# A change to a kernel

A Trainium2 kernel in Tile. Each change is traced through the code before it is run; then its result is given, and at the end why.

## The inputs

From the reference program:

~~~python
D_MODEL = 1024
BATCH = 1
SEQ = 512
DEPTH = 2
HEAD_DIM = 64
PLE_DIM = 256
D_FF = 4 * D_MODEL
EPS = 1e-6
GDN_WIDTH = D_MODEL // 4
GDN_HEADS = GDN_WIDTH // HEAD_DIM
CONV_WIDTH = 4
GDN_CHUNK = 64
MLSTM_WIDTH = D_MODEL // 4
MLSTM_HEADS = MLSTM_WIDTH // HEAD_DIM
MLSTM_CHUNK = 64
GATE_SOFTCAP = 15.0
SWA_WIDTH = D_MODEL - GDN_WIDTH - MLSTM_WIDTH
SWA_Q_HEADS = SWA_WIDTH // HEAD_DIM
SWA_KV_HEADS = SWA_Q_HEADS // 4
SWA_GROUP = SWA_Q_HEADS // SWA_KV_HEADS
SWA_WINDOW = 128
SWA_BLOCK = 128
ROPE_THETA = 500000.0
ROPE_DIM = HEAD_DIM // 4
MIX_WIDTH = GDN_WIDTH + MLSTM_WIDTH + SWA_WIDTH
IN_SPLITS = (
    GDN_WIDTH, GDN_WIDTH, GDN_WIDTH, GDN_WIDTH, GDN_HEADS, GDN_HEADS,
    MLSTM_WIDTH, MLSTM_WIDTH, MLSTM_WIDTH, MLSTM_WIDTH, MLSTM_HEADS, MLSTM_HEADS,
    SWA_WIDTH, SWA_KV_HEADS * HEAD_DIM, SWA_KV_HEADS * HEAD_DIM,
)
IN_COLS = sum(IN_SPLITS)
kernel_name = 'hybrid_gdn_mlstm_swa_trunk'
~~~

The reference program's inputs, by name, type and shape:

~~~text
x: float32 [1, 512, 1024]
p: float32 [2, 1, 512, 256]
positions: int32 [1, 512]
w_in: float32 [2, 1024, 2832]
conv_w: float32 [2, 4, 768]
gdn_a_log: float32 [2, 4]
gdn_dt_bias: float32 [2, 4]
gdn_norm: float32 [2, 64]
mlstm_i_bias: float32 [2, 4]
mlstm_f_bias: float32 [2, 4]
mlstm_norm: float32 [2, 256]
attn_sinks: float32 [2, 8]
w_out: float32 [2, 1024, 1024]
norm_mix: float32 [2, 1024]
norm_mlp: float32 [2, 1024]
w_up: float32 [2, 1024, 4096]
w_down: float32 [2, 4096, 1024]
norm_ple: float32 [2, 1024]
w_ple_gate: float32 [2, 1024, 1024]
w_ple_proj: float32 [2, 256, 1024]
norm_final: float32 [1024]
~~~

## The kernel

This version passes the check below. Parts that the changes do not touch are left out, as marked.

~~~python
from contextlib import ExitStack
import numpy as np
import concourse.bass as bass
import concourse.tile as tile
from concourse import mybir
from concourse._compat import with_exitstack
F32 = mybir.dt.float32
F32R = mybir.dt.float32r
I32 = mybir.dt.int32
U8 = mybir.dt.uint8
ACTF = mybir.ActivationFunctionType
ALU = mybir.AluOpType
AX = mybir.AxisListType
PSUM = bass.MemoryType.PSUM
DRAM = bass.MemoryType.DRAM
T = 512
D = 1024
L = 2
NB = 4
EPS = 1e-6
BIG = 1e30
NU = 22
MAGIC = float(0x5F3759DF)
ROUND = 12582912.0
C_ID = 0
C_ZM = 128
C_PM = 256
C_PD = 384
C_ML = 512
C_MG = 640
C_ONE = 768
C_IND = 896
C_SC = 898
C_N = 912
S_CONV = 0
S_GMIX = 24
S_GMLP = 32
S_GPLE = 40
S_GDN = 48
S_MLN = 49
S_SINK = 51
S_BIAS = 59
S_ALOG = 75
S_N = 79
@with_exitstack
def trunk(ctx, tc, xT, pT, pos, wfm, wtm, consts, negi, smalls, gfin, out, dbg=None, depth=L):
    nc = tc.nc
    V, A, G, PE = nc.vector, nc.scalar, nc.gpsimd, nc.tensor
    cp = ctx.enter_context(tc.tile_pool(name="cp", bufs=1))
    wp = ctx.enter_context(tc.tile_pool(name="wp", bufs=1))
    xs = ctx.enter_context(tc.tile_pool(name="xs", bufs=1))
    tp = ctx.enter_context(tc.tile_pool(name="tp", bufs=1))
    dp = ctx.enter_context(tc.tile_pool(name="dp", bufs=2, space=DRAM))
    pp = ctx.enter_context(tc.tile_pool(name="pp", bufs=1, space=PSUM))
    def mm_tile(name="mm"):
        return pp.tile([128, 512], F32, tag="mm", name=name, bufs=2)
    def ps_tile(shape, name):
        return pp.tile(shape, F32, tag="pg", name=name, bufs=3)
    def pa_tile(shape, name):
        return pp.tile(shape, F32, tag="pa", name=name, bufs=3)
    def f(ap):
        return ap.bitcast(F32)
    def dump(name, ap):
        if dbg is not None and name in dbg:
            nc.sync.dma_start(out=dbg[name], in_=ap)
    cst = cp.tile([128, C_N], F32, name="cst")
    nc.sync.dma_start(out=cst, in_=consts)
    ident = cst[:, C_ID:C_ID + 128]
    zm = cst[:, C_ZM:C_ZM + 128]
    pm = cst[:, C_PM:C_PM + 128]
    pd = cst[:, C_PD:C_PD + 128]
    ml = cst[:, C_ML:C_ML + 128]
    mg = cst[:, C_MG:C_MG + 128]
    ones = cst[:, C_ONE:C_ONE + 128]
    ind = cst[:, C_IND:C_IND + 2]
    sc = cst[:, C_SC:C_SC + 14]
    X = []
    for m in range(8):
        x_t = cp.tile([128, T], F32, tag="X", name="X", bufs=8)
        nc.sync.dma_start(out=x_t, in_=xT[m])
        X.append(x_t)
    sm = []
    for l in range(depth):
        s_t = cp.tile([128, S_N], F32, name=f"sm{l}")
        nc.sync.dma_start(out=s_t, in_=smalls[l])
        sm.append(s_t)
    gf = cp.tile([128, 8], F32, name="gf")
    nc.sync.dma_start(out=gf, in_=gfin)
    lem = cp.tile([128, 4, 128], U8, name="lem")
    for h in range(4):
        V.scalar_tensor_tensor(lem[:, h, :], ident, 1.0, ml, ALU.add, ALU.subtract)
    NCH = wfm.shape[1]
    state = {"next": 0, "q": [], "cur": None, "pos": 0}
    total = depth * NCH
    def hp_(n=1500):
        return tc.high_priority(offset=n)
    def w_load(i):
        with hp_():
            return w_load_(i)
    def w_load_(i):
        raw = wp.tile([128, 1024], F32, tag="raw", name="raw", bufs=2)
        nc.sync.dma_start(out=raw, in_=wfm[i // NCH, i % NCH])
        hi = wp.tile([128, 1024], F32R, tag="whi", name="whi", bufs=2)
        A.activation(out=hi, in_=raw, func=ACTF.Copy)
        lo = wp.tile([128, 1024], F32R, tag="wlo", name="wlo", bufs=2)
        (G if i % NCH < 27 else V).tensor_tensor(lo, raw, f(hi), ALU.subtract)
        return hi, lo
    def w_ahead(n):
        while len(state["q"]) < n and state["next"] < total:
            state["q"].append(w_load(state["next"]))
            state["next"] += 1
    def w_next():
        if state["cur"] is None or state["pos"] == 8:
            w_ahead(2)
            state["cur"] = state["q"].pop(0)
            state["pos"] = 0
        p = state["pos"]
        state["pos"] += 1
        hi, lo = state["cur"]
        return hi[:, p * 128:(p + 1) * 128], lo[:, p * 128:(p + 1) * 128]
    def mm3(ps, acts, start, stop):
        n = len(acts)
        for k, (ah, al) in enumerate(acts):
            wh, wl = w_next()
            PE.matmul(out=ps, lhsT=wh, rhs=ah, start=start and k == 0, stop=False)
            PE.matmul(out=ps, lhsT=wh, rhs=al, start=False, stop=False)
            PE.matmul(out=ps, lhsT=wl, rhs=ah, start=False, stop=stop and k == n - 1)
    def rsqrt(y, x, shape, pool, tag):
        t = pool.tile(shape, F32, tag=tag + "w", name=tag + "w", bufs=2)
        V.tensor_scalar(t.bitcast(I32), x.bitcast(I32), 1, None, ALU.logical_shift_right)
        V.tensor_scalar(y.bitcast(I32), t.bitcast(I32), -1.0, MAGIC, ALU.mult, ALU.add)
        for _ in range(3):
            V.tensor_tensor(t, y, y, ALU.mult)
            V.scalar_tensor_tensor(t, t, -0.5, x, ALU.mult, ALU.mult)
            V.scalar_tensor_tensor(y, t, 1.5, y, ALU.add, ALU.mult)
    def split(src, pool, tag, nbufs, gain=None):
        hi = pool.tile([128, T], F32R, tag=tag, name=tag + "h", bufs=nbufs)
        lo = pool.tile([128, T], F32R, tag=tag, name=tag + "l", bufs=nbufs)
        if gain is None:
            A.activation(out=hi, in_=src, func=ACTF.Copy)
            V.tensor_tensor(lo, src, f(hi), ALU.subtract)
        else:
            A.activation(out=hi, in_=src, func=ACTF.Copy, scale=gain)
            V.scalar_tensor_tensor(lo, src, gain, f(hi), ALU.mult, ALU.subtract)
        return hi, lo
    class Norm:
        def __init__(self):
            self.acc = tp.tile([128, T], F32, tag="acc", name="acc", bufs=1)
            self.n = 0
        def add(self, m):
            if self.n == 0:
                A.activation(out=self.acc, in_=X[m], func=ACTF.Square)
            else:
                q = tp.tile([128, T], F32, tag="sq", name="sq", bufs=2)
                A.activation(out=q, in_=X[m], func=ACTF.Square)
                (G if self.n < 6 else V).tensor_tensor(self.acc, self.acc, q, ALU.add)
            self.n += 1
        def finish(self):
# ... lines 159 to 162 left out
            ms = tp.tile([128, NB], F32, tag="ms", name="ms", bufs=2)
            V.tensor_scalar(ms, ps, 1.0 / D, EPS, ALU.mult, ALU.add)
            rT = tp.tile([128, NB], F32, tag="rT", name="rT", bufs=2)
            rsqrt(rT, ms, [128, NB], tp, "rn")
            pr = ps_tile([128, T], "rb")
            for b in range(NB):
                PE.matmul(out=pr[:, b * 128:(b + 1) * 128], lhsT=rT[:, b:b + 1].broadcast_to([128, 128]), rhs=ident,
                          start=True, stop=True)
            R = tp.tile([128, T], F32, tag="R", name="R", bufs=1)
            A.activation(out=R, in_=pr, func=ACTF.Copy)
            ri = tp.tile([128, NB], F32, tag="ri", name="ri", bufs=2)
            V.tensor_tensor(ri, ms, rT, ALU.mult)
            return rT, ri, R
    rope_d = dp.tile([2, 128, T], F32, name="rope_d", bufs=1)
    def rope_tables(us):
        pi = us([128, T], "pi").bitcast(I32)
        nc.sync.dma_start(out=pi, in_=pos.broadcast_to([128, T]))
        ang = us([128, T], "ang")
        V.tensor_copy(ang, pi)
        V.tensor_scalar(ang, ang, sc[:, 0:1], None, ALU.mult)
        for dst, off in ((1, 0.0), (0, 0.25)):
            k = us([128, T], "k")
            V.tensor_scalar(k, ang, float(np.float32(1.0 / (2 * np.pi))), off, ALU.mult, ALU.add)
            V.tensor_scalar(k, k, ROUND, ROUND, ALU.add, ALU.subtract)
            r = us([128, T], "r")
            V.scalar_tensor_tensor(r, k, -PI2[0], ang, ALU.mult, ALU.add)
            for c in PI2[1:]:
                V.scalar_tensor_tensor(r, k, -c, r, ALU.mult, ALU.add)
            if off:
                V.tensor_scalar(r, r, float(np.float32(np.pi / 2)), None, ALU.add)
            V.tensor_scalar(r, r, PI_LO, -PI_LO, ALU.min, ALU.max)
            A.activation(out=k, in_=r, func=ACTF.Sin)
            if dst:
                V.tensor_scalar(k, k, sc[:, 1:2], None, ALU.mult)
            nc.sync.dma_start(out=rope_d[dst], in_=k)
            dump(("rope_c", "rope_s")[dst], k)
    xd = dp.tile([8, 128, T], F32, tag="xd", name="xd", bufs=1)
    XS = [None] * 8
    nrm = Norm()
    for m in range(8):
        XS[m] = split(X[m], xs, "xs", 18, sm[0][:, S_GMIX + m:S_GMIX + m + 1])
        nrm.add(m)
    for l in range(depth):
        s_l = sm[l]
        mix = ExitStack()
        mp = mix.enter_context(tc.tile_pool(name=f"mp{l}", bufs=1))
        def tt(shape, name, bufs=1, tag=None, dt=F32):
            return mp.tile(shape, dt, tag=tag or name, name=name, bufs=bufs)
        def us(shape, name):
            return mp.tile(shape, F32, tag="s", name=name, bufs=7)
        def ms_(shape, name):
            return mp.tile(shape, F32, tag="m", name=name, bufs=7)
        def zs_(shape, name):
            return mp.tile(shape, F32, tag="z", name=name, bufs=2)
        def ws(shape, name):
            return mp.tile(shape, F32, tag="w4", name=name, bufs=2)
        def g2(shape, name):
            return mp.tile(shape, F32, tag="g2", name=name, bufs=3)
        def xt(shape, name):
            return cp.tile(shape, F32, tag="X", name=name, bufs=8)
        def q4(name):
            return mp.tile([128, T], F32, tag="q4", name=name, bufs=4)
        rT, rI, R = nrm.finish()
        dump(f"R{l}", R)
        V65m = tt([128, NB, 4, 65], "V65m")
        V65s = tt([128, NB, 2, 65], "V65s")
        r2T = tt([128, NB], "r2T")
        V.tensor_tensor(r2T, rT, rT, ALU.mult)
        V.tensor_copy(V65m[:, :, :, 64], rT.unsqueeze(2).broadcast_to([128, NB, 4]))
        G.memset(V65s[:, :, :, 64:65], 1.0)
        Gt = tt([128, NB, 16], "Gt")
        pst = [(ps_tile if b < 2 else pa_tile)([128, 400], "tok") for b in range(NB)]
        for c in range(4):
            raw = wp.tile([128, 1024], F32, tag="raw", name="raw", bufs=2)
            nc.sync.dma_start(out=raw[:, 0:800], in_=wtm[l, c])
            hi = wp.tile([128, 1024], F32R, tag="whi", name="whi", bufs=2)
            A.activation(out=hi[:, 0:800], in_=raw[:, 0:800], func=ACTF.Copy)
            lo = wp.tile([128, 1024], F32R, tag="wlo", name="wlo", bufs=2)
            V.tensor_tensor(lo[:, 0:800], raw[:, 0:800], f(hi[:, 0:800]), ALU.subtract)
            for kk in range(2):
                k = 2 * c + kk
                xh, xl = XS[k]
                wh, wl = hi[:, kk * 400:kk * 400 + 400], lo[:, kk * 400:kk * 400 + 400]
                for b in range(NB):
                    bs = slice(b * 128, (b + 1) * 128)
                    PE.matmul(out=pst[b], lhsT=xh[:, bs], rhs=wh, start=k == 0, stop=False)
                    PE.matmul(out=pst[b], lhsT=xh[:, bs], rhs=wl, start=False, stop=False)
                    PE.matmul(out=pst[b], lhsT=xl[:, bs], rhs=wh, start=False, stop=k == 7)
        for b in range(NB):
            r_b = rT[:, b:b + 1]
            V.tensor_scalar(Gt[:, b, :], pst[b][:, 384:400], r_b, None, ALU.mult)
            A.activation(out=V65m[:, b, :, 0:64], in_=pst[b][:, 0:256].rearrange("p (h d) -> p h d", h=4),
                         func=ACTF.Copy, scale=r2T[:, b:b + 1])
            A.activation(out=V65s[:, b, :, 0:64], in_=pst[b][:, 256:384].rearrange("p (h d) -> p h d", h=2),
                         func=ACTF.Copy, scale=r_b)
        V.tensor_tensor(Gt, Gt, s_l[:, S_BIAS:S_BIAS + 16].unsqueeze(1).broadcast_to([128, NB, 16]), ALU.add)
        beta = tt([128, NB, 4], "beta")
        A.activation(out=beta, in_=Gt[:, :, 0:4], func=ACTF.Tanh, scale=0.5)
        V.tensor_scalar(beta, beta, 0.5, 0.5, ALU.mult, ALU.add)
        cap = tt([128, NB, 8], "cap")
        A.activation(out=cap, in_=Gt[:, :, 8:16], func=ACTF.Tanh, scale=1.0 / 15.0)
# ... lines 264 to 271 left out
        A.activation(out=z8, in_=z8, func=ACTF.Exp, scale=-1.0)
# ... lines 273 to 285 left out
        A.activation(out=cvec[:, 0:4], in_=s_l[:, S_ALOG:S_ALOG + 4], func=ACTF.Exp)
# ... lines 287 to 300 left out
        A.activation(out=igr, in_=prB, func=ACTF.Copy)
# ... lines 302 to 311 left out
        scr = dp.tile([8, T], F32, tag="scr", name="scr")
# ... lines 313 to 327 left out
        def proj():
            ps = mm_tile("proj")
            mm3(ps, XS, True, True)
            return ps
        eg = tt([128, NB, 4], "eg")
        A.activation(out=eg, in_=gcc, func=ACTF.Exp)
        egl = tt([128, NB, 4], "egl")
        A.activation(out=egl, in_=col[:, 2, :, 0:4], func=ACTF.Exp)
        ekd = tt([128, NB, 4], "ekd")
        V.tensor_tensor(ekd, col[:, 2, :, 0:4], gcc, ALU.subtract)
        A.activation(out=ekd, in_=ekd, func=ACTF.Exp)
        qT, kT, vT = [], [], []
        pss = ps_tile([128, NB, 2, 4], "pss")
        for i in range(6):
            ps = proj()
            raw = us([128, 3 + T], "craw")
            G.memset(raw[:, 0:3], 0.0)
            V.tensor_tensor(raw[:, 3:3 + T], ps, R, ALU.mult)
            c_t = us([128, T], "cc")
            w0 = S_CONV + i * 4
            V.tensor_scalar(c_t, raw[:, 0:T], s_l[:, w0:w0 + 1], None, ALU.mult)
            for j in range(1, 4):
                V.scalar_tensor_tensor(c_t, raw[:, j:j + T], s_l[:, w0 + j:w0 + j + 1], c_t, ALU.mult, ALU.add)
            th = us([128, T], "th")
            A.activation(out=th, in_=c_t, func=ACTF.Tanh, scale=0.5)
            nm = ("qT", "kT", "vT")[i // 2]
            o_t = us([128, T], "vT") if i >= 4 else tt([128, T], f"{nm}{i % 2}")
            V.scalar_tensor_tensor(o_t, th, 1.0, c_t, ALU.add, ALU.mult)
            (qT, kT, vT)[i // 2].append(o_t)
            if i < 4:
                sq = us([128, T], "sqq")
                A.activation(out=sq, in_=o_t, func=ACTF.Square)
                t2 = i % 2
                for b in range(NB):
                    PE.matmul(out=pss[:, b, i // 2, 2 * t2:2 * t2 + 2], lhsT=sq[:, b * 128:(b + 1) * 128], rhs=ind,
                              start=True, stop=True)
        ssq = tt([128, NB, 2, 4], "ssq")
        V.tensor_scalar(ssq, pss, 4 * EPS, None, ALU.add)
        sk_ = ssq[:, :, 1, :]
        rk = tt([128, NB, 4], "rk")
        skc = tt([128, NB, 4], "skc")
        V.tensor_copy(skc, sk_)
        rsqrt(rk, skc, [128, NB, 4], mp, "rk")
        cv = tt([128, NB, 4], "cv")
        V.scalar_tensor_tensor(cv, rk, 0.5, beta, ALU.mult, ALU.mult)
        cA = tt([128, NB, 4], "cA")
        V.tensor_tensor(cA, rk, rk, ALU.mult)
        V.tensor_tensor(cA, cA, beta, ALU.mult)
        cS = tt([128, NB, 4], "cS")
        V.scalar_tensor_tensor(cS, cA, -1.0, eg, ALU.mult, ALU.mult)
        fq = tt([128, NB, 4], "fq")
        V.tensor_scalar(fq, ssq[:, :, 0, :], 64 * EPS, None, ALU.mult)
        kd = [tt([128, 4, 64], "kd", bufs=2) for _ in range(NB)]
        vb = [tt([128, 4, 64], f"vb{b}") for b in range(NB)]
        for src, dst, scl in ((kT, kd, ekd), (vT, vb, cv)):
            for b in range(NB):
                pt = ps_tile([128, 4, 64], "pt")
                for t2 in range(2):
                    PE.transpose(pt[:, 2 * t2:2 * t2 + 2, :].rearrange("p a d -> p (a d)"),
                                 src[t2][:, b * 128:(b + 1) * 128], ident)
                V.tensor_tensor(dst[b], pt, scl[:, b, :].unsqueeze(2).broadcast_to([128, 4, 64]), ALU.mult)
        At, PT = [], []
        Ab = ws([128, 32, 32], "Ab")
        scA = dp.tile([16, 4, 32, 32], F32, tag="scA", name="scA")
        scX = dp.tile([16, 4, 32, 32], F32, tag="scX", name="scX")
        for b in range(NB):
            gr = ms_([128, 4, 128], "gr")
            nc.sync.dma_start(out=gr, in_=scr[0:4, b * 128:(b + 1) * 128].unsqueeze(0).broadcast_to([128, 4, 128]))
            es = xt([128, 4, 128], f"At{b}")
            et = tt([128, 4, 128], f"PT{b}")
            G.affine_select(es, gr, [[0, 4], [-1, 128]], ALU.is_gt, BIG, base=0, channel_multiplier=1)
            G.affine_select(gr, gr, [[0, 4], [1, 128]], ALU.is_ge, -BIG, base=0, channel_multiplier=-1)
            for h in range(4):
                o = 2 * (h % 2) + h // 2
                A.activation(out=es[:, h, :], in_=es[:, h, :], func=ACTF.Exp, scale=-1.0, bias=gcc[:, b, h:h + 1])
                A.activation(out=et[:, o, :], in_=gr[:, h, :], func=ACTF.Exp, bias=ngc[:, b, h:h + 1])
            bs = slice(b * 128, (b + 1) * 128)
            a_t, p_t = es, et
            pe_ = [ps_tile([128, 2, 2, 128], "pkq") for _ in range(2)]
            for t2 in range(2):
                for e in range(2):
                    hs = slice(64 * e, 64 * e + 64)
                    PE.matmul(out=pe_[e][:, 0, t2, :], lhsT=kT[t2][hs, bs], rhs=kT[t2][hs, bs], start=True, stop=True)
                for e in range(2):
                    hs = slice(64 * e, 64 * e + 64)
                    PE.matmul(out=pe_[e][:, 1, t2, :], lhsT=kT[t2][hs, bs], rhs=qT[t2][hs, bs], start=True, stop=True)
            for h in range(4):
                V.scalar_tensor_tensor(a_t[:, h, :], pe_[h % 2][:, 0, h // 2, :], cA[:, b, h:h + 1], es[:, h, :],
                                       ALU.mult, ALU.mult)
            for e in range(2):
                V.tensor_tensor(p_t[:, 2 * e:2 * e + 2, :], pe_[e][:, 1], et[:, 2 * e:2 * e + 2, :], ALU.mult)
            At.append(a_t)
            PT.append(p_t)
            for q in range(4):
                qs = slice(32 * q, 32 * q + 32)
                nc.sync.dma_start(out=scA[b * 4:b * 4 + 4, q].rearrange("h i j -> i h j"), in_=a_t[qs, :, qs])
        for hf in range(2):
# ... lines 425 to 434 left out
        XB = g2([128, 16, 32], "XB")
# ... lines 436 to 439 left out
        YB = g2([128, 16, 32], "YB")
        V.transpose(YB.rearrange("p u c -> p (u c)"), XB.rearrange("p u c -> p (u c)"))
        Y = tt([128, 16, 128], "Y")
        G.memset(Y, 0.0)
        for q in range(4):
            qs = slice(32 * q, 32 * q + 32)
            A.activation(out=Y[qs, :, qs], in_=YB[qs], func=ACTF.Copy)
        X64 = ws([64, 16, 64], "X64")
        G.memset(X64, 0.0)
        A.activation(out=X64[0:32, :, 0:32], in_=XB[0:32], func=ACTF.Copy)
        A.activation(out=X64[32:64, :, 32:64], in_=XB[32:64], func=ACTF.Copy)
        t2p = ps_tile([128, 16, 32], "t2p")
        t2s = g2([128, 16, 32], "t2s")
        y1p = ps_tile([128, 16, 32], "y1p")
        x1p = ps_tile([64, 16, 32], "x1p")
        for p in range(2):
            lo_, hi_ = slice(64 * p, 64 * p + 32), slice(64 * p + 32, 64 * p + 64)
            for u in range(16):
                PE.matmul(out=t2p[lo_, u, :], lhsT=At[u // 4][hi_, u % 4, lo_], rhs=YB[hi_, u, :], start=True, stop=True)
            V.tensor_copy(t2s[lo_], t2p[lo_])
        for p in range(2):
            lo_, hi_ = slice(64 * p, 64 * p + 32), slice(64 * p + 32, 64 * p + 64)
            for u in range(16):
                PE.matmul(out=y1p[lo_, u, :], lhsT=XB[lo_, u, :], rhs=t2s[lo_, u, :], start=True, stop=True)
            V.tensor_scalar(Y[lo_, :, hi_], y1p[lo_], -1.0, None, ALU.mult)
        for u in range(16):
            PE.matmul(out=x1p[32:64, u, :], lhsT=t2s[0:32, u, :], rhs=XB[0:32, u, :], start=True, stop=True)
        V.tensor_scalar(X64[32:64, :, 0:32], x1p[32:64], -1.0, None, ALU.mult)
        T2b = ws([64, 16, 64], "T2b")
        for g8 in range(2):
            units = range(8 * g8, 8 * g8 + 8)
            t2q = ps_tile([64, 8, 64], "t2q")
            for u in units:
                PE.matmul(out=t2q[:, u % 8, :], lhsT=At[u // 4][64:128, u % 4, 0:64], rhs=Y[64:128, u, 64:128],
                          start=True, stop=True)
            A.activation(out=T2b[:, 8 * g8:8 * g8 + 8, :], in_=t2q, func=ACTF.Copy)
            y2q = ps_tile([64, 8, 64], "y2q")
            for u in units:
                PE.matmul(out=y2q[:, u % 8, :], lhsT=X64[:, u, :], rhs=T2b[:, u, :], start=True, stop=True)
            V.tensor_scalar(Y[0:64, 8 * g8:8 * g8 + 8, 64:128], y2q, -1.0, None, ALU.mult)
        dump(f"Y{l}", Y)
        On = ws([128, NB, 4, 64], "On")
        S_prev = None
        pyt = []
        for b in range(NB):
            bs = slice(b * 128, (b + 1) * 128)
            if b == 0:
                r_t = vb[0]
            else:
                pks = [ps_tile([128, 2, 2, 64], "pks") for _ in range(2)]
                for w in range(2):
                    for t2 in range(2):
                        for e in range(2):
                            hs = slice(64 * e, 64 * e + 64)
                            PE.matmul(out=pks[e][:, w, t2, :], lhsT=(kT, qT)[w][t2][hs, bs], rhs=S_prev[hs, t2, :],
                                      start=True, stop=True)
                r_t = tt([128, 4, 64], "r_t", bufs=2)
                for h in range(4):
                    V.scalar_tensor_tensor(r_t[:, h, :], pks[h % 2][:, 0, h // 2, :], cS[:, b, h:h + 1], vb[b][:, h, :], ALU.mult, ALU.add)
            pv = ps_tile([128, 4, 64], "pv")
            for h in range(4):
                PE.matmul(out=pv[:, h, :], lhsT=Y[:, b * 4 + h, :], rhs=r_t[:, h, :], start=True, stop=True)
            vn = tt([128, 4, 64], "vn", bufs=2)
            A.activation(out=vn, in_=pv, func=ACTF.Copy)
            if b < NB - 1:
                psd = ps_tile([128, 2, 64], "psd")
                for h in range(4):
                    hs = slice(64 * (h % 2), 64 * (h % 2) + 64)
                    PE.matmul(out=psd[hs, h // 2, :], lhsT=kd[b][:, h, :], rhs=vn[:, h, :], start=True, stop=True)
                S_new = tt([128, 2, 64], "S", bufs=2)
                for h in range(4):
                    hs = slice(64 * (h % 2), 64 * (h % 2) + 64)
                    if b == 0:
                        V.tensor_copy(S_new[hs, h // 2, :], psd[hs, h // 2, :])
                    else:
                        V.scalar_tensor_tensor(S_new[hs, h // 2, :], S_prev[hs, h // 2, :], egl[hs, b, h:h + 1],
                                               psd[hs, h // 2, :], ALU.mult, ALU.add)
                S_prev = S_new
            po = ps_tile([128, 4, 64], "po")
            for h in range(4):
                PE.matmul(out=po[:, h, :], lhsT=PT[b][:, 2 * (h % 2) + h // 2, :], rhs=vn[:, h, :], start=True, stop=True)
            o_b = On[:, b]
            if b == 0:
                V.tensor_copy(o_b, po)
            else:
                for e in range(2):
                    V.tensor_tensor(o_b[:, e::2, :], pks[e][:, 1], eg[:, b, e::2].unsqueeze(2).broadcast_to([128, 2, 64]),
                                    ALU.mult)
                V.tensor_tensor(o_b, o_b, po, ALU.add)
            sqo = tt([128, 4, 64], "sqo", bufs=2)
            A.activation(out=sqo, in_=o_b, func=ACTF.Square)
            so = tt([128, 4], "so", bufs=2)
            V.tensor_reduce(so, sqo, AX.X, ALU.add)
            V.scalar_tensor_tensor(so, so, 1.0 / 64.0, fq[:, b, :], ALU.mult, ALU.add)
            ro = tt([128, 4], "ro", bufs=2)
            rsqrt(ro, so, [128, 4], mp, "ro")
            V.tensor_tensor(o_b, o_b, ro.unsqueeze(2).broadcast_to([128, 4, 64]), ALU.mult)
        dump(f"On{l}", On)
        mqT, mkT = [], []
        for i in range(4):
            ps = proj()
            o_t = q4("mqk")
            with hp_():
                A.activation(out=o_t, in_=ps, func=ACTF.Copy)
            (mqT, mkT)[i // 2].append(o_t)
        cc = tt([128, NB, NB, 4], "mcc")
        for J in range(NB):
            V.tensor_tensor(cc[:, J, J, :], ig8[:, J, 0:4], col[:, 0, J, 4:8], ALU.subtract)
            for I in range(J + 1, NB):
                V.tensor_tensor(cc[:, J, I, :], cc[:, J, I - 1, :], col[:, 2, I - 1, 4:8], ALU.add)
        mfl = tt([128, NB, 4], "mfl")
        A.activation(out=mfl, in_=col[:, 1, :, 4:8], func=ACTF.Exp, scale=-1.0)
        V.scalar_tensor_tensor(mfl, mfl, 8.0, rI.unsqueeze(2).broadcast_to([128, NB, 4]), ALU.mult, ALU.mult)
        NM = [tt([128, NB, 2, 64], f"NM{i}") for i in range(2)]
        den = tt([128, NB, 4], "den")
        sso = tt([128, NB, 4], "sso")
        for h in range(4):
            hs = slice(64 * (h % 2), 64 * (h % 2) + 64)
            Mr = ms_([128, T], "Mr")
            nc.sync.dma_start(out=Mr, in_=scr[4 + h:5 + h, :].broadcast_to([128, T]))
            pnm = pa_tile([128, NB, 65], "pnm")
            PTm = []
            MrD = ms_([128, NB, 128], "MrD")
            G.affine_select(MrD, Mr.rearrange("p (b t) -> p b t", b=NB), [[0, NB], [1, 128]], ALU.is_ge, BIG, base=0,
                            channel_multiplier=-1)
            for J in range(NB):
                w = T - 128 * J
                e = ms_([128, T], "me")
                js = slice(128 * J, 128 * J + 128)
                A.activation(out=e[:, js], in_=MrD[:, J, :], func=ACTF.Exp, scale=-1.0, bias=cc[:, J, J, h:h + 1])
                for I in range(J + 1, NB):
# ... lines 571 to 588 left out
        den2 = den.rearrange("p b h -> p (b h)")
        V.scalar_tensor_tensor(dn, den2, -1.0, den2, ALU.mult, ALU.max)
        V.tensor_tensor(dn, dn, mfl.rearrange("p b h -> p (b h)"), ALU.max)
        V.tensor_tensor(dn, dn, dn, ALU.mult)
        V.tensor_scalar(dn, dn, EPS, None, ALU.mult)
        V.scalar_tensor_tensor(sso, sso, 1.0 / 64.0, dn, ALU.mult, ALU.add)
        rm_ = tt([128, 16], "rm_")
        rsqrt(rm_, sso, [128, 16], mp, "rm")
        rm4 = rm_.rearrange("p (b h) -> p b h", b=NB)
        for t2 in range(2):
            G.tensor_tensor(NM[t2], NM[t2], rm4[:, :, 2 * t2:2 * t2 + 2].unsqueeze(3).broadcast_to([128, NB, 2, 64]),
                            ALU.mult)
            if dbg and f"NM{l}" in dbg:
                for b in range(NB):
                    nc.sync.dma_start(out=dbg[f"NM{l}"][:, b, 2 * t2:2 * t2 + 2], in_=NM[t2][:, b])
        if l == 0:
            rope_tables(us)
        RC = us([128, T], "RC")
        nc.sync.dma_start(out=RC, in_=rope_d[0])
        G.tensor_tensor(RC, RC, R, ALU.mult)
        RS = us([128, T], "RS")
        nc.sync.dma_start(out=RS, in_=rope_d[1])
        G.tensor_tensor(RS, RS, R, ALU.mult)
        sqT = []
        def rope(dst):
            ps = proj()
            sh = us([128, T], "rsh")
            with hp_():
                V.stream_shuffle(sh, ps, SHUF)
                V.tensor_tensor(dst, ps, RC, ALU.mult)
            G.tensor_tensor(sh, sh, RS, ALU.mult)
            G.tensor_tensor(dst, dst, sh, ALU.add)
        for i in range(4):
            o_t = xt([128, T], "sq")
            rope(o_t)
            sqT.append(o_t)
        skT = tt([128, T], "skT")
        rope(skT)
        dump(f"skT{l}", skT)
        s8 = tt([128, 8], "s8")
        V.tensor_scalar(s8, s_l[:, S_SINK:S_SINK + 8], 8.0, None, ALU.mult)
        ys = [tt([128, 8, 64], f"ys{b}") for b in range(NB)]
        for b in range(NB):
            bs = slice(b * 128, (b + 1) * 128)
            pbs = slice(b * 128 - 128, b * 128)
            for kv in range(2):
                ks = slice(64 * kv, 64 * kv + 64)
                pcur = pa_tile([128, 4, 128], "pcur")
                for i in range(4):
                    PE.matmul(out=pcur[:, i, :], lhsT=sqT[i][ks, bs], rhs=skT[ks, bs], start=True, stop=True)
                rr = us([128, 4, 128], "srr")
                if b:
                    pprv = pa_tile([128, 4, 128], "pprv")
                    for i in range(4):
                        PE.matmul(out=pprv[:, i, :], lhsT=sqT[i][ks, bs], rhs=skT[ks, pbs], start=True, stop=True)
                    A.activation(out=rr, in_=pprv, func=ACTF.Copy)
                else:
                    G.memset(rr, -BIG)
                V.copy_predicated(rr, lem, pcur)
                mx = tt([128, 4], "smx", bufs=2)
                V.tensor_reduce(mx, rr, AX.X, ALU.max)
                V.tensor_tensor(mx, mx, s8[:, 4 * kv:4 * kv + 4], ALU.max)
                nm = tt([128, 4], "snm", bufs=2)
                V.tensor_scalar(nm, mx, -0.125, None, ALU.mult)
                for i in range(4):
                    A.activation(out=rr[:, i, :], in_=rr[:, i, :], func=ACTF.Exp, scale=0.125, bias=nm[:, i:i + 1])
                es_ = tt([128, 4], "ses", bufs=2)
                V.tensor_tensor(es_, s8[:, 4 * kv:4 * kv + 4], mx, ALU.subtract)
                A.activation(out=es_, in_=es_, func=ACTF.Exp, scale=0.125)
                ptr = pa_tile([128, 4, 128], "ptr")
                for i in range(4):
                    PE.transpose(ptr[:, i, :], rr[:, i, :], ident)
                pc_ = us([128, 4, 128], "spc")
                A.activation(out=pc_, in_=ptr, func=ACTF.Copy)
                if b:
                    pp_ = us([128, 4, 128], "spp")
                    G.affine_select(pp_, pc_, [[0, 4], [-1, 128]], ALU.is_gt, 0.0, base=0, channel_multiplier=1)
                G.affine_select(pc_, pc_, [[0, 4], [1, 128]], ALU.is_ge, 0.0, base=0, channel_multiplier=-1)
                pov = pa_tile([128, 4, 65], "pov")
                for i in range(4):
                    PE.matmul(out=pov[:, i, :], lhsT=pc_[:, i, :], rhs=V65s[:, b, kv, :], start=True, stop=b == 0)
                    if b:
                        PE.matmul(out=pov[:, i, :], lhsT=pp_[:, i, :], rhs=V65s[:, b - 1, kv, :], start=False, stop=True)
                V.tensor_tensor(es_, es_, pov[:, :, 64], ALU.add)
                V.reciprocal(es_, es_)
                V.tensor_tensor(ys[b][:, 4 * kv:4 * kv + 4, :], pov[:, :, 0:64],
                                es_.unsqueeze(2).broadcast_to([128, 4, 64]), ALU.mult)
        for b in range(NB if dbg and f"ys{l}" in dbg else 0):
            nc.sync.dma_start(out=dbg[f"ys{l}"][:, b], in_=ys[b])
        zs, os_ = [], []
        for i in range(4):
            ps = proj()
            u = zs_([128, T], "gu")
            with hp_():
                V.tensor_tensor(u, ps, R, ALU.mult)
            th = zs_([128, T], "th")
            A.activation(out=th, in_=u, func=ACTF.Tanh, scale=0.5)
            o_t = q4("zo")
            if i < 2:
                V.tensor_scalar(u, u, s_l[:, S_GDN:S_GDN + 1], None, ALU.mult)
                V.scalar_tensor_tensor(o_t, th, 1.0, u, ALU.add, ALU.mult)
                zs.append(o_t)
            else:
                V.tensor_scalar(o_t, th, 1.0, s_l[:, S_MLN + i - 2:S_MLN + i - 1], ALU.add, ALU.mult)
                os_.append(o_t)
        xsrc = xT if l == 0 else xd
        def out_group(ys_, last):
            for m in range(8):
                if not last:
                    X[m] = xt([128, T], "X")
                    nc.sync.dma_start(out=X[m], in_=xsrc[m])
                ps = mm_tile("outp")
                mm3(ps, ys_, True, True)
                with hp_():
                    V.tensor_tensor(X[m], X[m], ps, ALU.add)
                    if last:
                        last(m)
        yc = []
        for t2 in range(4):
            pt = pa_tile([128, T], "pty")
            for b in range(NB):
                PE.transpose(pt[:, b * 128:(b + 1) * 128],
                             ys[b][:, 2 * t2:2 * t2 + 2, :].rearrange("p a d -> p (a d)"), ident)
            yc.append(split(pt, xs, "xs", 18))
        yb = []
        for t2 in range(2):
            pt = pa_tile([128, T], "pty")
            for b in range(NB):
                PE.transpose(pt[:, b * 128:(b + 1) * 128], NM[t2][:, b].rearrange("p h d -> p (h d)"), ident)
# ... lines 718 to 722 left out
        for t2 in range(2):
# ... lines 724 to 730 left out
        XS = [None] * 8
        nrm = Norm()
        def fin_mlp(m):
            XS[m] = split(X[m], xs, "xs", 18, s_l[:, S_GMLP + m:S_GMLP + m + 1])
            nrm.add(m)
# ... lines 736 to 739 left out
        hp = mlp.enter_context(tc.tile_pool(name=f"hp{l}", bufs=1))
        HB = 38
        rT, rI, R = nrm.finish()
        XG = [None] * 8
        for g in range(4):
            hid = []
            for m in range(8):
                ps = mm_tile("up")
                mm3(ps, XS, True, True)
                a_t = hp.tile([128, T], F32, tag="ha", name="ha", bufs=2)
                V.scalar_tensor_tensor(a_t, ps, 0.0, R, ALU.max, ALU.mult)
                f_t = hp.tile([128, T], F32, tag="hf", name="hf", bufs=2)
# ... lines 752 to 763 left out
        praw = hp.tile([128, 2, T], F32, name="praw")
# ... lines 765 to 767 left out
        XS = [None] * 8
        nrm = Norm()
        for m in range(8):
# ... lines 771 to 774 left out
            u = hp.tile([128, T], F32, tag="ha", name="gu", bufs=2)
# ... lines 776 to 785 left out
    fp = ctx.enter_context(tc.tile_pool(name="fp", bufs=1))
    for m in range(8):
        o_t = fp.tile([128, T], F32, tag="fin", name="fin", bufs=8)
        V.scalar_tensor_tensor(o_t, X[m], gf[:, m:m + 1], R, ALU.mult, ALU.mult)
        nc.sync.dma_start(out=out[m], in_=o_t)
SHUF = [(i + 8 if i < 8 else i - 8) if i < 16 else i for i in range(32)]
def _split_2pi():
    rest = 2 * np.pi
    parts = []
    for bits in (6, 8, 10):
        e = np.floor(np.log2(rest)) + 1
        s = 2.0 ** (bits - e)
        c = np.floor(rest * s) / s
        parts.append(float(c))
        rest -= c
    parts.append(float(np.float32(rest)))
    return parts
PI2 = _split_2pi()
PI_LO = float(np.nextafter(np.float32(np.pi), np.float32(0)))
def const_arrays():
# ... lines 806 to 828 left out
    return cst, neg
def stationary(w, ks, ms):
    return [w[k * 128:(k + 1) * 128, m * 128:(m + 1) * 128] for m in ms for k in ks]
OFF = dict(gq=0, gk=256, gv=512, gz=768, gb=1024, ga=1028, mq=1032, mk=1288, mv=1544, mo=1800, mi=2056, mf=2060,
           sq=2064, sk=2576, sv=2704)
def pack(x, p, positions, w_in, conv_w, gdn_a_log, gdn_dt_bias, gdn_norm, mlstm_i_bias, mlstm_f_bias, mlstm_norm,
         attn_sinks, w_out, norm_mix, norm_mlp, w_up, w_down, norm_ple, w_ple_gate, w_ple_proj, norm_final):
    def a(v):
        return np.asarray(v)
# ... lines 838 to 841 left out
    for l in range(L):
# ... lines 843 to 850 left out
        for ks in ((4, 5, 6, 7, 2, 3), (0, 1)):
# ... lines 852 to 870 left out
        s[:, S_GDN] = np.tile(a(gdn_norm)[l], 2)
# ... lines 872 to 882 left out
NAMES = ["xT", "pT", "pos", "wfm", "wtm", "consts", "negi", "smalls", "gfin"]
def kernel(**inputs):
# ... lines 885 to 888 left out
    args = [nc.dram_tensor(n, arrays[n].shape, mybir.dt.from_np(arrays[n].dtype), kind="ExternalInput").ap()
            for n in NAMES]
    out = nc.dram_tensor("outT", (8, 128, T), F32, kind="ExternalOutput").ap()
# ... lines 892 to 898 left out
~~~

## The check

Each version is built for the chip and then run in the instruction-level simulator with its race detector on. The run must end, and the outputs must be finite and agree with the reference within bounds. A version can fail by a data race, a semaphore race, a deadlock, NaN or inf, wrong values, a read of memory that it has not written, or a refusal by the build. The simulator fills memory that was never written with NaN and refuses most reads of bytes that still belong to an earlier tile. Tile gives a tile its slot at its first write; tiles of one tag take their slots in the order in which the code first writes them, while other ready work may be reordered; a deadlock over slots is found when the kernel is built. The race detector takes semaphore waits and drains, with what follows from them, as order. Queue order serves between TensorE's matmuls and transposes, except in the row-tile case below; on another engine it does not order a compute instruction's write after an earlier compute instruction's read, whatever the distance. It also counts as data races, when nothing orders them, two engines on one PSUM bank and 32-partition quadrant, reads included; two matmuls from different row tiles of one tiling mode into one bank and quadrant; and two Pool instructions in which different Q7 cores both read or both write the same 16 partitions, the cores being counted from each operand's start partition. A wait on an engine's compute instruction covers its earlier compute instructions. Most reads of SBUF or PSUM bytes last written under another tensor's name are refused, padding included.

## Change 1, to the kernel above

~~~diff
--- before.py
+++ after.py
@@ -55,9 +55,9 @@
     def mm_tile(name="mm"):
         return pp.tile([128, 512], F32, tag="mm", name=name, bufs=2)
     def ps_tile(shape, name):
-        return pp.tile(shape, F32, tag="pg", name=name, bufs=3)
+        return pp.tile(shape, F32, tag="pg", name=name, bufs=2)
     def pa_tile(shape, name):
-        return pp.tile(shape, F32, tag="pa", name=name, bufs=3)
+        return pp.tile(shape, F32, tag="pa", name=name, bufs=4)
     def f(ap):
         return ap.bitcast(F32)
     def dump(name, ap):
@@ -209,9 +209,9 @@
         def tt(shape, name, bufs=1, tag=None, dt=F32):
             return mp.tile(shape, dt, tag=tag or name, name=name, bufs=bufs)
         def us(shape, name):
-            return mp.tile(shape, F32, tag="s", name=name, bufs=7)
+            return mp.tile(shape, F32, tag="s", name=name, bufs=5)
         def ms_(shape, name):
-            return mp.tile(shape, F32, tag="m", name=name, bufs=7)
+            return mp.tile(shape, F32, tag="m", name=name, bufs=6)
         def zs_(shape, name):
             return mp.tile(shape, F32, tag="z", name=name, bufs=2)
         def ws(shape, name):
@@ -377,15 +377,15 @@
         V.scalar_tensor_tensor(cS, cA, -1.0, eg, ALU.mult, ALU.mult)
         fq = tt([128, NB, 4], "fq")
         V.tensor_scalar(fq, ssq[:, :, 0, :], 64 * EPS, None, ALU.mult)
-        kd = [tt([128, 4, 64], "kd", bufs=2) for _ in range(NB)]
         vb = [tt([128, 4, 64], f"vb{b}") for b in range(NB)]
-        for src, dst, scl in ((kT, kd, ekd), (vT, vb, cv)):
-            for b in range(NB):
-                pt = ps_tile([128, 4, 64], "pt")
-                for t2 in range(2):
-                    PE.transpose(pt[:, 2 * t2:2 * t2 + 2, :].rearrange("p a d -> p (a d)"),
-                                 src[t2][:, b * 128:(b + 1) * 128], ident)
-                V.tensor_tensor(dst[b], pt, scl[:, b, :].unsqueeze(2).broadcast_to([128, 4, 64]), ALU.mult)
+        def token_major(src, dst, scl, b):
+            pt = ps_tile([128, 4, 64], "pt")
+            for t2 in range(2):
+                PE.transpose(pt[:, 2 * t2:2 * t2 + 2, :].rearrange("p a d -> p (a d)"),
+                             src[t2][:, b * 128:(b + 1) * 128], ident)
+            V.tensor_tensor(dst, pt, scl[:, b, :].unsqueeze(2).broadcast_to([128, 4, 64]), ALU.mult)
+        for b in range(NB):
+            token_major(vT, vb[b], cv, b)
         At, PT = [], []
         Ab = ws([128, 32, 32], "Ab")
         scA = dp.tile([16, 4, 32, 32], F32, tag="scA", name="scA")
@@ -479,23 +479,26 @@
             V.tensor_scalar(Y[0:64, 8 * g8:8 * g8 + 8, 64:128], y2q, -1.0, None, ALU.mult)
         dump(f"Y{l}", Y)
         On = ws([128, NB, 4, 64], "On")
-        S_prev = None
-        pyt = []
+        S2 = [tt([128, 2, 128], f"S{i}") for i in range(2)]
+        for i in range(2):
+            G.memset(S2[i], 0.0)
         for b in range(NB):
             bs = slice(b * 128, (b + 1) * 128)
             if b == 0:
                 r_t = vb[0]
             else:
-                pks = [ps_tile([128, 2, 2, 64], "pks") for _ in range(2)]
+                S_c = S2[b % 2]
+                pks = ps_tile([128, 2, 4, 64], "pks")
                 for w in range(2):
                     for t2 in range(2):
-                        for e in range(2):
-                            hs = slice(64 * e, 64 * e + 64)
-                            PE.matmul(out=pks[e][:, w, t2, :], lhsT=(kT, qT)[w][t2][hs, bs], rhs=S_prev[hs, t2, :],
-                                      start=True, stop=True)
+                        PE.matmul(out=pks[:, w, 2 * t2:2 * t2 + 2, :].rearrange("p a d -> p (a d)"),
+                                  lhsT=(kT, qT)[w][t2][:, bs], rhs=S_c[:, t2, :], start=True, stop=True)
                 r_t = tt([128, 4, 64], "r_t", bufs=2)
                 for h in range(4):
-                    V.scalar_tensor_tensor(r_t[:, h, :], pks[h % 2][:, 0, h // 2, :], cS[:, b, h:h + 1], vb[b][:, h, :], ALU.mult, ALU.add)
+                    V.scalar_tensor_tensor(r_t[:, h, :], pks[:, 0, h, :], cS[:, b, h:h + 1], vb[b][:, h, :], ALU.mult, ALU.add)
+            if b < NB - 1:
+                kd = tt([128, 4, 64], "kd", bufs=2)
+                token_major(kT, kd, ekd, b)
             pv = ps_tile([128, 4, 64], "pv")
             for h in range(4):
                 PE.matmul(out=pv[:, h, :], lhsT=Y[:, b * 4 + h, :], rhs=r_t[:, h, :], start=True, stop=True)
@@ -505,16 +508,15 @@
                 psd = ps_tile([128, 2, 64], "psd")
                 for h in range(4):
                     hs = slice(64 * (h % 2), 64 * (h % 2) + 64)
-                    PE.matmul(out=psd[hs, h // 2, :], lhsT=kd[b][:, h, :], rhs=vn[:, h, :], start=True, stop=True)
-                S_new = tt([128, 2, 64], "S", bufs=2)
+                    PE.matmul(out=psd[hs, h // 2, :], lhsT=kd[:, h, :], rhs=vn[:, h, :], start=True, stop=True)
+                S_n = S2[(b + 1) % 2]
                 for h in range(4):
                     hs = slice(64 * (h % 2), 64 * (h % 2) + 64)
                     if b == 0:
-                        V.tensor_copy(S_new[hs, h // 2, :], psd[hs, h // 2, :])
+                        V.tensor_copy(S_n[hs, h // 2, hs], psd[hs, h // 2, :])
                     else:
-                        V.scalar_tensor_tensor(S_new[hs, h // 2, :], S_prev[hs, h // 2, :], egl[hs, b, h:h + 1],
+                        V.scalar_tensor_tensor(S_n[hs, h // 2, hs], S_c[hs, h // 2, hs], egl[hs, b, h:h + 1],
                                                psd[hs, h // 2, :], ALU.mult, ALU.add)
-                S_prev = S_new
             po = ps_tile([128, 4, 64], "po")
             for h in range(4):
                 PE.matmul(out=po[:, h, :], lhsT=PT[b][:, 2 * (h % 2) + h // 2, :], rhs=vn[:, h, :], start=True, stop=True)
@@ -522,9 +524,7 @@
             if b == 0:
                 V.tensor_copy(o_b, po)
             else:
-                for e in range(2):
-                    V.tensor_tensor(o_b[:, e::2, :], pks[e][:, 1], eg[:, b, e::2].unsqueeze(2).broadcast_to([128, 2, 64]),
-                                    ALU.mult)
+                V.tensor_tensor(o_b, pks[:, 1], eg[:, b, :].unsqueeze(2).broadcast_to([128, 4, 64]), ALU.mult)
                 V.tensor_tensor(o_b, o_b, po, ALU.add)
             sqo = tt([128, 4, 64], "sqo", bufs=2)
             A.activation(out=sqo, in_=o_b, func=ACTF.Square)
@@ -628,51 +628,60 @@
         s8 = tt([128, 8], "s8")
         V.tensor_scalar(s8, s_l[:, S_SINK:S_SINK + 8], 8.0, None, ALU.mult)
         ys = [tt([128, 8, 64], f"ys{b}") for b in range(NB)]
-        for b in range(NB):
+        def scores(b, kv, j):
+            ks = slice(64 * kv, 64 * kv + 64)
             bs = slice(b * 128, (b + 1) * 128)
-            pbs = slice(b * 128 - 128, b * 128)
-            for kv in range(2):
-                ks = slice(64 * kv, 64 * kv + 64)
-                pcur = pa_tile([128, 4, 128], "pcur")
-                for i in range(4):
-                    PE.matmul(out=pcur[:, i, :], lhsT=sqT[i][ks, bs], rhs=skT[ks, bs], start=True, stop=True)
-                rr = us([128, 4, 128], "srr")
+            k0 = max(b - 1, 0) * 128
+            n = (b + 1) * 128 - k0
+            psc = pa_tile([128, 2, n], "psc")
+            for i in range(2):
+                PE.matmul(out=psc[:, i, :], lhsT=sqT[2 * j + i][ks, bs], rhs=skT[ks, k0:k0 + n], start=True, stop=True)
+            rr = tt([128, 2, 128], "srr", bufs=3)
+            if b:
+                A.activation(out=rr, in_=psc[:, :, 0:128], func=ACTF.Copy)
+            else:
+                G.memset(rr, -BIG)
+            V.copy_predicated(rr, lem[:, 0:2, :], psc[:, :, n - 128:n])
+            h0 = 4 * kv + 2 * j
+            mx = tt([128, 2], "smx", bufs=2)
+            V.tensor_reduce(mx, rr, AX.X, ALU.max)
+            nm = tt([128, 2], "snm", bufs=2)
+            V.tensor_tensor(nm, mx, s8[:, h0:h0 + 2], ALU.max)
+            V.tensor_scalar(nm, nm, -0.125, None, ALU.mult)
+            for i in range(2):
+                A.activation(out=rr[:, i, :], in_=rr[:, i, :], func=ACTF.Exp, scale=0.125, bias=nm[:, i:i + 1])
+            es_ = tt([128, 2], "ses", bufs=3)
+            V.tensor_tensor(es_, s_l[:, S_SINK + h0:S_SINK + h0 + 2], nm, ALU.add)
+            A.activation(out=es_, in_=es_, func=ACTF.Exp)
+            return rr, es_
+        def values(b, kv, j, rr, es_):
+            h0 = 4 * kv + 2 * j
+            pt = pa_tile([128, 512], "ptv")
+            ptr = pt[:, 0:256].rearrange("p (i q) -> p i q", i=2)
+            pov = pt[:, 256:386].rearrange("p (i d) -> p i d", i=2)
+            for i in range(2):
+                PE.transpose(ptr[:, i, :], rr[:, i, :], ident)
+            pc_ = tt([128, 2, 128], "spc", bufs=2)
+            V.tensor_tensor(pc_, ptr, ml.unsqueeze(1).broadcast_to([128, 2, 128]), ALU.mult)
+            if b:
+                pp_ = tt([128, 2, 128], "spp", bufs=2)
+                V.tensor_tensor(pp_, ptr, mg.unsqueeze(1).broadcast_to([128, 2, 128]), ALU.mult)
+            for i in range(2):
+                PE.matmul(out=pov[:, i, :], lhsT=pc_[:, i, :], rhs=V65s[:, b, kv, :], start=True, stop=b == 0)
                 if b:
-                    pprv = pa_tile([128, 4, 128], "pprv")
-                    for i in range(4):
-                        PE.matmul(out=pprv[:, i, :], lhsT=sqT[i][ks, bs], rhs=skT[ks, pbs], start=True, stop=True)
-                    A.activation(out=rr, in_=pprv, func=ACTF.Copy)
-                else:
-                    G.memset(rr, -BIG)
-                V.copy_predicated(rr, lem, pcur)
-                mx = tt([128, 4], "smx", bufs=2)
-                V.tensor_reduce(mx, rr, AX.X, ALU.max)
-                V.tensor_tensor(mx, mx, s8[:, 4 * kv:4 * kv + 4], ALU.max)
-                nm = tt([128, 4], "snm", bufs=2)
-                V.tensor_scalar(nm, mx, -0.125, None, ALU.mult)
-                for i in range(4):
-                    A.activation(out=rr[:, i, :], in_=rr[:, i, :], func=ACTF.Exp, scale=0.125, bias=nm[:, i:i + 1])
-                es_ = tt([128, 4], "ses", bufs=2)
-                V.tensor_tensor(es_, s8[:, 4 * kv:4 * kv + 4], mx, ALU.subtract)
-                A.activation(out=es_, in_=es_, func=ACTF.Exp, scale=0.125)
-                ptr = pa_tile([128, 4, 128], "ptr")
-                for i in range(4):
-                    PE.transpose(ptr[:, i, :], rr[:, i, :], ident)
-                pc_ = us([128, 4, 128], "spc")
-                A.activation(out=pc_, in_=ptr, func=ACTF.Copy)
-                if b:
-                    pp_ = us([128, 4, 128], "spp")
-                    G.affine_select(pp_, pc_, [[0, 4], [-1, 128]], ALU.is_gt, 0.0, base=0, channel_multiplier=1)
-                G.affine_select(pc_, pc_, [[0, 4], [1, 128]], ALU.is_ge, 0.0, base=0, channel_multiplier=-1)
-                pov = pa_tile([128, 4, 65], "pov")
-                for i in range(4):
-                    PE.matmul(out=pov[:, i, :], lhsT=pc_[:, i, :], rhs=V65s[:, b, kv, :], start=True, stop=b == 0)
-                    if b:
-                        PE.matmul(out=pov[:, i, :], lhsT=pp_[:, i, :], rhs=V65s[:, b - 1, kv, :], start=False, stop=True)
-                V.tensor_tensor(es_, es_, pov[:, :, 64], ALU.add)
-                V.reciprocal(es_, es_)
-                V.tensor_tensor(ys[b][:, 4 * kv:4 * kv + 4, :], pov[:, :, 0:64],
-                                es_.unsqueeze(2).broadcast_to([128, 4, 64]), ALU.mult)
+                    PE.matmul(out=pov[:, i, :], lhsT=pp_[:, i, :], rhs=V65s[:, b - 1, kv, :], start=False, stop=True)
+            V.tensor_tensor(es_, es_, pov[:, :, 64], ALU.add)
+            V.reciprocal(es_, es_)
+            V.tensor_tensor(ys[b][:, h0:h0 + 2, :], pov[:, :, 0:64], es_.unsqueeze(2).broadcast_to([128, 2, 64]), ALU.mult)
+        units = [(b, kv, j) for b in range(NB) for kv in range(2) for j in range(2)]
+        pend = []
+        for un in units:
+            pend.append((un, scores(*un)))
+            if len(pend) == 3:
+                un_, st_ = pend.pop(0)
+                values(*un_, *st_)
+        for un_, st_ in pend:
+            values(*un_, *st_)
         for b in range(NB if dbg and f"ys{l}" in dbg else 0):
             nc.sync.dma_start(out=dbg[f"ys{l}"][:, b], in_=ys[b])
         zs, os_ = [], []
~~~

### Trace

1. The diff, hunk by hunk.
 - PSUM tags: "pg" 3 to 2 bufs, "pa" 3 to 4, "mm" stays 2.
 - SBUF tags: "s" 7 to 5, "m" 7 to 6.
 - `kd` is no longer built for all blocks ahead. `token_major` builds `vb` first, and `kd` inside the state loop for b < 3.
 - The state tile becomes two block-diagonal tiles `S2[0]`, `S2[1]` of [128, 2, 128], zeroed by Pool. `pks` becomes one [128, 2, 4, 64] tile.
 - The output line becomes one `V.tensor_tensor(o_b, pks[:, 1], eg...)`.
 - Sliding-window attention becomes `scores`/`values` over 16 units of two heads, two units ahead. Its work tiles leave tag "s" for srr (3), spc (2) and spp (2); smx, snm (2) and ses (3) keep their own tags. Masks come from `ml` and `mg`.

2. PSUM count: 2 + 2 + 4 = 8 banks of 2 KiB, which is what the Trainium skill's PSUM page gives per partition. `pks` is 2·4·64 = 512 fp32, one bank. `psc` is 2·128 at b = 0 and 2·256 = 512 otherwise. `ptv` is 512.

3. Does any place need three "pg" tiles live at once?
 - `pst` takes two "pg" and two "pa".
 - `pss` is alone from projection 0 to the `ssq` read. `pe_` takes two, both read within the same b.
 - `t2p`, `y1p`, `x1p` are three names, but `t2p` is last read by `V.tensor_copy(t2s[lo_], t2p[lo_])` at p = 1, before `y1p` is first written. `x1p` therefore takes its slot.
 - State loop at b = 1: `pks` in slot 0; `pt` in slot 1, freed by the `kd` multiply; `pv` in slot 1, freed by the `vn` copy; `psd` in slot 1, freed by the four `S_n` writes; `po` in slot 1. The `o_b` lines free both. None of the freeing instructions needs a later "pg" tile. b = 2 repeats this; b = 3 skips `pt` and `psd`.
 - Some row and mLSTM code is left out and is not counted.

4. Tag "s" with 5 slots. At i = 5 of the convolution, vT0 is held while craw, cc, th and vT1 come. craw ends with the last tap, before th is written, so five are enough. `rope_tables`: pi, ang, k, r, k take five, and the second r takes pi's slot, pi having died at `V.tensor_copy(ang, pi)`. Later RC and RS are held and rsh rotates over three. `srr`, `spc`, `spp` no longer draw here.

5. Tag "m" with 6 slots. Per mLSTM head: Mr, MrD and me for J = 0..3, six in all. The next head's Mr needs a slot freed by this head's last reads, which come earlier. In the first printed use, `gr` takes one slot per b. Left-out lines might add a user; the printed count fits exactly.

6. SBUF space. Freed: two "s" tiles of 2060 B (2080 padded) and one "m" tile of 2048, 6208 B. Added: srr 3072, spc 2048, spp 2048, S2 2048 less the old S 1024, 8192 B, plus about 100 B of small tiles. Net is near 2.1 KB. The printed tiles sum as cp 21216, wp 24576, xs 36864, tp 8448 and mp about 118400, near 209500 B. The limit is near 212992 B, so about 3.4 KB stays for left-out names such as `col`, `ig8`, `z8` and `igr`. The full total cannot be formed, since their shapes and tags are not printed. This stays a risk without a finding.

7. State parity. b = 0 writes `S2[(0+1) % 2]` = S2[1]; b = 1 reads S2[1] and writes S2[0]; b = 2 reads S2[0] and writes S2[1]; b = 3 reads S2[1]. Is any of the 128x128 unwritten? `G.memset(S2[i], 0.0)` covers each whole tile, and only `[hs, h // 2, hs]` is overwritten. Off-diagonal blocks stay 0 throughout. Pool-then-Vector order, and b = 2's write after b = 1's PE and Vector reads, are tracked accesses of one tile, which Tile waits for.

8. Is the head order right after merging? For t2, K spans both heads in `(kT, qT)[w][t2][:, bs]`. Column block e of `S_c[:, t2, :]` is nonzero only on partitions 64e to 64e+63, so `pks[:, w, 2*t2 + e, :]` is head 2·t2 + e. `cS[:, b, h:h + 1]`, `vb[b][:, h, :]` and `eg[:, b, :]` use the same order. K is now 128, so no two row tiles meet in the single `pks` bank.

9. `kd` order. It is written before `psd` reads it, and only for b < 3, as is `psd`. `kT` has tags of its own and stays alive; `vT` is freed after the `vb` loop. `pyt` has no use in any printed line and was empty.

10. Scores. At b = 0, n = 128 and `psc[:, :, 0:128]` is the current block. At b = 1, k0 = 0 and n = 256, with the previous block first and the current one at `n - 128:n`. At b = 3, k0 = 256. All lie inside 512. Unit (b, kv, j) uses heads 4·kv + 2·j + i with `sqT[2 * j + i][ks, bs]`, the old numbering. One `psc` sees one kv, thus one row tile. Scalar and Vector both read its bank, but the predicated copy follows the Scalar copy through `rr`.

11. Softmax arithmetic: nm = -0.125·max(mx, 8·sink), and es = exp(sink + nm), equal to the old exp(0.125·(8·sink - m)). At b = 0 the masked score -1e30 gives exp of a large negative, 0 and finite.

12. Masks. The old selects keep column ≥ partition for the current block and partition > column for the previous. `lem` = ident + 1 - ml must be 0 above the diagonal and nonzero on and below it, so `ml` is 1 above and 0 below. The added `ident` makes sense only if the diagonal of `ml` is 1, matching the first select. `mg` is filled in `const_arrays`, left out; its name and place beside `ml` fit the strict complement, but no printed line proves it. Each multiply has one PSUM input and one SBUF input, which Vector may take.

13. `ptr` and `pov` share one bank. Could the `pp_` read of `ptr` run against the first `pov` matmul, which needs only `pc_`? Both multiplies are issued before the matmuls, and Tile orders two engines on one bank of a tensor, so each `pov` matmul waits for both reads. That also keeps i = 1's `start=True` from becoming ready ahead of i = 0's accumulate, whose bits it would clear (PSUM page of the Trainium skill); PE order then gives start, add, start, add. The transposes precede these clears, and their data were already consumed.

14. Slots in the pipeline. Units 0, 1, 2 fill the three srr and ses slots. `values(0)` then reads rr0 and es0 before `scores(3)` is written in code order; the tail drains two units. "pa" goes psc0, psc1, psc2, ptv0, psc3 over four slots, and psc0 is freed by its own predicated copy. No cycle arises. `pov` is columns 256 to 385, 2·65, and only written columns are read.

15. Weighing. No printed line gives a fault. The riskiest new access is `pov` in the bank of `ptr`, closed by the order Tile sets within one tile's bank. What remains open is SBUF room and left-out users of the shortened tags. The forecast is a pass, with a build refusal over space as the likeliest alternative.

Verdict before the run: it passes the check (chance of passing: 82 in 100).

### Result

The version passed the check.

## Why change 1 passed

A near version deadlocked:

~~~text
DeadlockException: Deadlock detected!
Tile pt_760 (needed by I-761, InstMatmult from kernel.py::386) is waiting for a slot of tag 'pg' of pool 'pp' (bufs=2); all of that tag's slots are held by pt_752, pt_756.
Tile kd_738 (needed by I-755, InstTensorTensor from kernel.py::388) is waiting for a slot of tag 'kd' (without tag= or offset=, a tile's tag is its name) of pool 'mp0' (bufs=2); all of that tag's slots are held by kd_736, kd_737.
[cut]
~~~

From that version to this one:

~~~diff
--- before.py
+++ after.py
@@ -378,13 +378,13 @@
         fq = tt([128, NB, 4], "fq")
         V.tensor_scalar(fq, ssq[:, :, 0, :], 64 * EPS, None, ALU.mult)
-        kd = [tt([128, 4, 64], "kd", bufs=2) for _ in range(NB)]
         vb = [tt([128, 4, 64], f"vb{b}") for b in range(NB)]
-        for src, dst, scl in ((kT, kd, ekd), (vT, vb, cv)):
-            for b in range(NB):
-                pt = ps_tile([128, 4, 64], "pt")
-                for t2 in range(2):
-                    PE.transpose(pt[:, 2 * t2:2 * t2 + 2, :].rearrange("p a d -> p (a d)"),
-                                 src[t2][:, b * 128:(b + 1) * 128], ident)
-                V.tensor_tensor(dst[b], pt, scl[:, b, :].unsqueeze(2).broadcast_to([128, 4, 64]), ALU.mult)
+        def token_major(src, dst, scl, b):
+            pt = ps_tile([128, 4, 64], "pt")
+            for t2 in range(2):
+                PE.transpose(pt[:, 2 * t2:2 * t2 + 2, :].rearrange("p a d -> p (a d)"),
+                             src[t2][:, b * 128:(b + 1) * 128], ident)
+            V.tensor_tensor(dst, pt, scl[:, b, :].unsqueeze(2).broadcast_to([128, 4, 64]), ALU.mult)
+        for b in range(NB):
+            token_major(vT, vb[b], cv, b)
         At, PT = [], []
         Ab = ws([128, 32, 32], "Ab")
@@ -497,4 +497,7 @@
                 for h in range(4):
                     V.scalar_tensor_tensor(r_t[:, h, :], pks[:, 0, h, :], cS[:, b, h:h + 1], vb[b][:, h, :], ALU.mult, ALU.add)
+            if b < NB - 1:
+                kd = tt([128, 4, 64], "kd", bufs=2)
+                token_major(kT, kd, ekd, b)
             pv = ps_tile([128, 4, 64], "pv")
             for h in range(4):
@@ -506,5 +509,5 @@
                 for h in range(4):
                     hs = slice(64 * (h % 2), 64 * (h % 2) + 64)
-                    PE.matmul(out=psd[hs, h // 2, :], lhsT=kd[b][:, h, :], rhs=vn[:, h, :], start=True, stop=True)
+                    PE.matmul(out=psd[hs, h // 2, :], lhsT=kd[:, h, :], rhs=vn[:, h, :], start=True, stop=True)
                 S_n = S2[(b + 1) % 2]
                 for h in range(4):
~~~

The tightest place is "pg" cut to `bufs=2` while "kd" also has `bufs=2`. In the passing version `kd = tt([128, 4, 64], "kd", bufs=2)` and `token_major(kT, kd, ekd, b)` sit in the state loop. A third kd (b = 2) waits only for the b = 0 `psd` matmuls, which come earlier, so its `pt` is freed.

The near version wrote all four kd ahead. The ids step by four, so likely pt_752 is kT's b = 2 tile and pt_756 its b = 3 tile. I-755, the multiply reading pt_752, needs kd_738, but kd_736 and kd_737 hold both kd slots. kd_736 is released only after the b = 0 `psd` matmuls, which need `vn`, hence `pv`, a "pg" tile. Both "pg" slots are held by the stuck pt tiles, so pt_760 (the first vT tile) cannot start either. The message gives the two waits; the return path comes from the code.

The kernel before the change had the same early list. There `bufs=3` left one "pg" slot moving: the vT tiles, each `pe_` tile, `t2p`, `y1p`, `x1p`, each `t2q` and `y2q`, `pv` and `psd` can pass through it in turn, until kd[0] is freed. That path is traced from the printed code, without the left-out lines; only the pass was run.

On a chip. No chip run of this version is shown, and a pass in the simulator leaves that open.

The trace in hindsight. The forecast was right. Step 3 decided it: `pt` is "freed by the `kd` multiply", and no freeing instruction needs a later "pg" tile. Step 9 put kd before `psd`. Neither asked whether that multiply must itself wait for one of two kd slots, the wait in the near version's message; step 15 ranked `pov` beside `ptr` as riskiest instead.

Step 6 is false in "plus about 100 B of small tiles": smx, snm and ses go from six to seven slots, 32 B more at its own padding, so net growth is 8192 + 32 - 6208 = 2016 B. Its 209500 B total recounts.

Steps 3, 5, 6 and 12 rested partly on left-out lines. The pass settles SBUF room, the shortened tags and, within the check's bounds, `mg`.

To carry over. When a PSUM tag loses a slot, check each evacuation that frees one for a wait on its destination's slot: if that slot is released only by work needing the same PSUM tag, tiles filled ahead of their use can deadlock the build.
